# A change to a kernel

A Trainium2 kernel in Tile. Each change is traced through the code before it is run; then its result is given, and at the end why.

## The inputs

From the reference program:

~~~python
D_MODEL = 1024
BATCH = 1
SEQ = 512
DEPTH = 2
N_MIXERS = 4
HEAD_DIM = 64
ROPE_THETA = 500000.0
ROT_DIM = HEAD_DIM // 4
Q_BLOCK = 128
A_HEADS = 16
A_KV_HEADS = 4
A_WINDOW = 128
B_HEADS = 16
B_Q_RANK = 384
B_KV_RANK = 256
B_NOPE = 64
B_ROPE = 32
B_V = 64
C_HEADS = 16
C_KV_HEADS = 4
C_CMP_LEN = 32
C_CMP_STRIDE = 16
C_CMP_HIDDEN = 128
C_SEL_LEN = 64
C_N_SEL = 16
C_WINDOW = 512
D_HEADS = 8
D_SUB = 64
M_GROUPS = 4
M_PER_GROUP = 8
M_EXPERTS = M_GROUPS * M_PER_GROUP
M_TOPK = 2
M_HIDDEN = 512
LN_EPS = 1e-5
RMS_EPS = 1e-6
CTX_LEN = 256
GRID_W = 64
EPS = 1e-6
NEG_INF = -1e30
GLA_HEADS = 6
GLA_DK = 32
GLA_DV = 64
GLA_LOWRANK = 16
GLA_TAU = 16.0
GLA_CHUNK = 16
ROPE_BASE = 10000.0
SC_WIDTH = 256
SC_GROUPS = 4
NA_HEADS = 6
NA_DH = 64
NA_WIN_ROWS = 8
NA_WIN_COLS = 16
FFN_DIM = 2816
GLA_QK = GLA_HEADS * GLA_DK
GLA_V = GLA_HEADS * GLA_DV
NA_W = NA_HEADS * NA_DH
MIX_WIDTH = GLA_V + SC_WIDTH + NA_W
_drawn_inputs = setup_inputs
def setup_inputs(seed=0):
    out = dict(first_inputs(seed))
    for name, value in second_inputs(seed + 1).items():
        if name != "x":
            out[name + "_2"] = value
    return out
def setup_inputs(seed=0):
    import zlib
    import numpy as np
    out = dict(_drawn_inputs(seed))
    spreads = {}
    factors = {'a_sinks': 6.532,
     'b_q_norm': 8.0,
     'b_kv_norm': 7.293,
     'gla_wg2_fw_2': 2.717,
     'gla_bg_fw_2': 8.0,
     'gla_wg2_bw_2': 2.858,
     'gla_bg_bw_2': 8.0,
     'gla_norm_g_2': 6.408,
     'sc_conv_b_2': 8.0,
     'na_rpb_2': 64.0,
     'ffn_conv_b_2': 7.059,
     'norm_ffn_g_2': 2.954}
    for name, (base, spread) in spreads.items():
        noise = np.random.default_rng([zlib.crc32(name.encode()), seed]).standard_normal(out[name].shape)
        drawn = base * np.exp(spread * noise) if base else spread * noise
        out[name] = jnp.asarray(drawn.astype(out[name].dtype))
    for name, factor in factors.items():
        out[name] = (out[name] * factor).astype(out[name].dtype)
    return out
~~~

## The kernel

This version passes the check below. Parts that the changes do not touch are left out, as marked.

~~~python
import copy
from contextlib import ExitStack, contextmanager, nullcontext
import numpy as np
import concourse.bass as bass
import concourse.tile as tile
import concourse.bacc as bacc
from concourse import mybir
from concourse.bass_utils import run_bass_kernel_spmd
F32 = mybir.dt.float32
F32R = mybir.dt.float32r
BF16 = mybir.dt.bfloat16
I32 = mybir.dt.int32
# ... lines 13 to 16 left out
PSUM = bass.MemoryType.PSUM
NEG = -1e30
def shape_constants():
# ... lines 20 to 33 left out
    def rope(half, rot):
# ... lines 35 to 38 left out
        pk = lambda a: a.reshape(4, 128, rot).transpose(1, 0, 2).reshape(128, 4 * rot)
# ... lines 40 to 46 left out
    pk = lambda a: a.reshape(4, 128, -1).transpose(1, 0, 2).reshape(128, -1)
# ... lines 48 to 62 left out
    for nm, b, lo in (("na0", 0, 0), ("na1", 1, 8), ("na3", 3, 33)):
# ... lines 64 to 78 left out
CONST_N = [0] * 5
for _k, _v in CONSTS.items():
    _g = 0 if _k == "ident" else 2 if _k in SECOND else 3 if _k in MOE else 4 if _k in MLA else 1
    CONST_AT[_k] = (_g, CONST_N[_g], _v.shape[1])
    CONST_N[_g] += _v.shape[1]
def packed_constants(g):
    return np.ascontiguousarray(np.concatenate([v for k, v in CONSTS.items() if CONST_AT[k][0] == g], 1))
def bcast_rows(ap, n, parts=128):
    return bass.AP(tensor=ap.tensor, offset=ap.offset, ap=[[0, parts], [1, n]])
class Net:
    def __init__(self, nc, tc, ins, ctx):
        self.nc, self.tc, self.ins = nc, tc, ins
        self.side, self.banks = "left", {}
        self.cst = {}
        self.load_consts(self.pool(ctx, "consts", 1), 0)
        self.ident = self.c("ident")
# ... lines 95 to 108 stand in the diff
    def load_consts(self, pool, g):
        self.cst[g] = pool.tile([128, CONST_N[g]], F32, name=f"cst{g}")
        self.nc.sync.dma_start(self.cst[g], self.ins[f"consts{g}"])
        if g == 2:
            self.andm = pool.tile([128, 4, 128], I32, name="andm")
            self.nc.sync.dma_start(self.andm, self.ins["masks"].rearrange("p (d i) -> p d i", d=4))
    def c(self, name):
        g, o, n = CONST_AT[name]
        return self.cst[g][:, o:o + n]
    def dma(self, out, src):
        with self.tc.high_priority() if self.side == "right" else nullcontext():
# ... lines 120 to 129 stand in the diff
            raw = self.granule([128, step, n])
            self.dma(raw[:, :k1 - k0], src[:, k0:k1])
            hi, lo = self.split_granule(raw, k1 - k0)
            his += [hi[:, k] for k in range(k1 - k0)]
            los += [lo[:, k] for k in range(k1 - k0)]
        return his, los
    def split_granule(self, raw, n):
# ... lines 137 to 148 stand in the diff
                self.whp = self.pool(es, "whp", whp)
            self.lp = self.pool(es, "lp", 2)
            yield
    def split(self, hi, lo, src):
        self.nc.scalar.copy(hi, src)
        self.nc.vector.tensor_tensor(lo, src, hi.bitcast(F32), op=ALU.subtract)
    def mm3(self, ps, ah, al, bh, bl, start, stop):
        mm = self.nc.tensor.matmul
        mm(ps, ah, bh, start=start, stop=False)
        mm(ps, ah, bl, start=False, stop=False)
        mm(ps, al, bh, start=False, stop=stop)
# ... lines 160 to 171 left out
    def dense_tok(self, aT, w, tiles, kc, n, tag="mm"):
        for t in tiles:
            ps = self.bank(tag, [128, n])
            s = slice(t * 128, t * 128 + 128)
            for k in range(kc):
                self.mm3(ps, aT[0][:, k, s], aT[1][:, k, s], w[0][k], w[1][k], k == 0, k == kc - 1)
            yield t, ps
# ... lines 179 to 185 left out
        for _ in range(3):
# ... lines 187 to 191 left out
    def ln_params(self, i, k):
        nc = self.nc
        gb = [self.granule([128, 1024]) for _ in range(2)]
        for t, nm in zip(gb, ("ln_g", "ln_b")):
            nc.sync.dma_start(t, bcast_rows(self.ins[nm][i, k], 1024))
        return gb
    def layer_norm(self, out, r, gb):
        nc = self.nc
        st = self.sp.tile([128, 2, 6], F32, name="ln_st")
        mv = self.sp.tile([128, 2], F32, name="ln_mv")
        for a in range(2):
            nc.vector.bn_stats(st[:, a], r[:, 512 * a:512 * a + 512])
        nc.vector.bn_aggr(mv, st)
        y = self.rstd(mv[:, 1:2], 1e-5)
        nb = self.sp.tile([128, 1], F32, name="ln_nb")
        nc.vector.scalar_tensor_tensor(nb, mv[:, 0:1], -1.0, y, op0=ALU.mult, op1=ALU.mult)
        nc.scalar.activation(out, r, AF.Identity, scale=y, bias=nb)
        nc.vector.tensor_tensor(out, out, gb[0], op=ALU.mult)
        nc.vector.tensor_tensor(out, out, gb[1], op=ALU.add)
    def rope_half(self, out, src, cos, sin, nh, rot, off):
        nc = self.nc
        h = rot // 2
        ta = self.sp.tile([128, nh, rot], F32, name="rp_a", tag=f"rp_a{nh}_{rot}")
        tb = self.sp.tile([128, nh, rot], F32, name="rp_b", tag=f"rp_b{nh}_{rot}")
        bc = lambda a: a[:, None, :].to_broadcast([128, nh, a.shape[1]])
        nc.vector.tensor_tensor(ta, src[:, :, off:off + rot], bc(cos), op=ALU.mult)
        nc.vector.tensor_tensor(tb[:, :, :h], src[:, :, off + h:off + rot], bc(sin[:, :h]), op=ALU.mult)
# ... lines 219 to 237 stand in the diff
            kd = self.sp.tile([128, 4, 2, 64], F32, name="kd")
            pk = ps[:, :256].rearrange("p (h d) -> p h d", d=64)
            nc.scalar.copy(kd[:, :, 0, 16:], pk[:, :, 16:])
            self.rope_half(kd[:, :, 0], pk, tab("cosA", t, 16), tab("sinA", t, 16), 4, 16, 0)
            nc.scalar.copy(v[:, t], ps[:, 256:])
# ... lines 243 to 246 left out
            nc.scalar.copy(kT[:, :, t * 128:t * 128 + 128], tp)
        def q_slice(s):
            w = self.load_w(wsl(512 * s))
            qT = self.lp.tile([128, 4, 512], F32, name="qT")
# ... lines 251 to 260 left out
        def attend(s, qT, t):
            for hk in range(2):
                kv = 2 * s + hk
                k0 = max(0, t * 128 - 128)
                nk = t * 128 + 128 - k0
                mask = self.c("maskA")[:, 256 - nk:]
                pm = self.lp.tile([128, 4, 256], F32, name="pm")
                mx = self.sp.tile([128, 4], F32, name="mx")
                for g in range(4):
                    sc = self.bank("sc")
                    r = slice(64 * (g % 2), 64 * (g % 2) + 64)
                    nc.tensor.matmul(sc[:, :nk], qT[r, 2 * hk + g // 2, t * 128:t * 128 + 128],
                                     kT[r, kv, k0:k0 + nk], start=True, stop=True)
                    nc.vector.tensor_tensor_reduce(pm[:, g, :nk], sc[:, :nk], mask, 1.0, NEG, ALU.add, ALU.max,
                                                   accum_out=mx[:, g:g + 1])
# ... lines 276 to 289 stand in the diff
        nm, den, r = sm("sx_n"), sm("sx_d"), sm("sx_r")
        if sink is None:
            nc.vector.tensor_scalar(nm, mx, -scale, None, op0=ALU.mult)
        else:
# ... lines 294 to 296 left out
            es = sm("sx_e")
            nc.vector.tensor_tensor(es, sink, m, op=ALU.subtract)
            nc.scalar.activation(es, es, AF.Exp)
        for g in range(nh):
            nc.scalar.activation(pm[:, g, :nk], pm[:, g, :nk], AF.Exp, bias=nm[:, g:g + 1], scale=scale,
                                 accum_out=den[:, g:g + 1])
        if sink is not None:
            nc.vector.tensor_tensor(den, den, es, op=ALU.add)
# ... lines 305 to 311 stand in the diff
        for c in range(ncn):
            tp = self.bank("tp", [128, 4, 128])
            for g in range(nh):
                nc.tensor.transpose(tp[:, g], pm[:, g, 128 * c:128 * c + 128], self.ident)
            pT = self.lp.tile([128, 4, 128], F32, name="pT", bufs=2)
            (nc.scalar.copy if c % 2 else nc.vector.tensor_copy)(pT[:, :nh], tp[:, :nh])
            for g in range(nh):
# ... lines 319 to 355 stand in the diff
            for t, ps in self.dense_tok(xT, w, range(4), 8, n):
                ss = self.sp.tile([128, 1], F32, name="ss")
                cn = self.lp.tile([128, 384], F32, name="cn")
# ... lines 359 to 362 left out
                if kn == 2:
                    pk = ps[:, 256:288].rearrange("p (h d) -> p h d", h=1)
                    self.rope_half(kr[:, t:t + 1], pk, tab("cosB", t, 32), tab("sinB", t, 32), 1, 32, 0)
                tp = self.bank("tp", [128, 4, 128])
                for k in range(kn):
                    nc.tensor.transpose(tp[:, k], cn[:, 128 * k:128 * k + 128], self.ident)
                for k in range(kn):
                    o = (slice(None), k0 + k, slice(t * 128, t * 128 + 128))
                    g = gains[:, k0 + k:k0 + k + 1]
# ... lines 372 to 380 stand in the diff
                nc.tensor.transpose(tp[:96, h], src[:, h], self.ident)
# ... lines 382 to 396 stand in the diff
                pq = ps.rearrange("p (h d) -> p h d", d=96)
                q = self.sp.tile([128, 4, 96], F32, name="qB")
# ... lines 399 to 406 stand in the diff
                    mask = self.c("maskB")[:, 512 - nk:]
                    pm = self.lp.tile([128, 2, 512], F32, name="pmB")
                    mx = self.sp.tile([128, 2], F32, name="mxB")
                    for g in range(2):
                        sc = self.bank("sc")
                        nc.tensor.matmul(sc[:, :nk], qT[a][:, g, t * 128:t * 128 + 128], kT[a][:, g, :nk], start=True,
                                         stop=True)
# ... lines 414 to 430 stand in the diff
        nc, ins, tc = self.nc, self.ins, self.tc
        sm = lambda shape, nm, dt=F32: self.sp.tile(shape, dt, name=nm, tag=nm, bufs=1)
        V = nc.vector
        wr = self.lp.tile([128, 8, 36], F32, name="wr", bufs=1)
# ... lines 435 to 438 left out
        for t in range(4):
            xT = self.lp.tile([128, 8, 128], F32, name="xTr", tag="xg")
# ... lines 441 to 451 left out
        def first_max(src, n, iota, out, mx):
            V.tensor_reduce(mx, src, axis=AX.X, op=ALU.max)
            key = sm([128, 4, n], f"key{n}")
# ... lines 455 to 481 left out
        first = True
        for t in range(5):
            for u in range(min(t + 1, 4)):
                lhs = self.c("before") if u == t else self.c("ones")
                nc.tensor.matmul(pr[:, t], lhs, M[:, u], start=first, stop=t == 4 and u == 3, skip_group_check=True)
                first = False
# ... lines 488 to 514 left out
        for nm, m in (("idx1", M1), ("idx2", M2)):
# ... lines 516 to 537 left out
        def expert(xg, wg, wu, wd, y):
# ... lines 539 to 548 left out
            hT = self.lp.tile([128, 4, 64], F32, name="hT")
            V.tensor_copy(hT, tp)
            py = self.bank("mm")
            for k in range(4):
                for h in range(2):
                    nc.tensor.matmul(py[64 * h:64 * h + 64], hT[:, k], wd[k][:, 512 * h:512 * h + 512], start=k == 0,
                                     stop=k == 3)
            nc.scalar.copy(y, py)
        def stream(shape):
            self.nstream += 1
            if self.nstream % 14 < 4:
                return self.granule(shape)
            return self.lp.tile(shape, F32, name="wx", tag="wx", bufs=10)
        self.nstream = -1
        w_g, w_u, w_d = ins["moe_w_gate"][i], ins["moe_w_up"][i], ins["moe_w_down"][i]
        for p in range(16):
            xg = gather(rkm[:, :, 2 * p:2 * p + 2], 2)
            for j in range(2):
                e = 2 * p + j
                ws = []
                for src, kk in ((w_g, 8), (w_u, 8), (w_d, 4)):
                    parts = []
                    for h in range(4):
                        w = stream([128, kk // 4, 4096 // kk])
                        nc.sync.dma_start(w, src[e].rearrange("(p k) f -> p k f", k=kk)[:, h * kk // 4:(h + 1) * kk // 4])
                        parts += [w[:, k] for k in range(kk // 4)]
# ... lines 575 to 583 left out
        with tc.For_i(0, n_over, 1):
# ... lines 585 to 597 left out
            fi, ws = sm([128, 1], "fi"), []
            for src, kk in ((ins["moe_w_gate"], 8), (ins["moe_w_up"], 8), (ins["moe_w_down"], 4)):
                parts = []
# ... lines 601 to 620 left out
        alpha = 4 ** 0.25
        lnp = self.ln_params(i, 1)
        for t in range(4):
            ys = []
            for k in range(2):
                y = stream([128, 1024])
                nc.gpsimd.indirect_dma_start(out=y, out_offset=None, in_=y_rows,
                                             in_offset=bass.IndirectOffsetOnAxis(ap=idx[k][:, t:t + 1], axis=0))
                ys.append(y)
            r = ys[0]
            nc.scalar.activation(r, r, AF.Copy, scale=W1[:, t:t + 1])
# ... lines 632 to 641 stand in the diff
            for r, nm in enumerate(("c_2", "c_ctx_2")):
# ... lines 643 to 645 left out
            sT = lp.tile([128, 8, 32], F32, name="sT")
            nc.vector.memset(sT, 0.0)
            nc.scalar.activation(sT[:, :, :2], cc, AF.Silu)
            for l in range(2):
                w = ins["w_ada_2"][l].rearrange("(p k) n -> p k n", k=8)
                for b in range(3):
# ... lines 652 to 662 left out
                    row = lp.tile([128, 512], F32, name="row")
                    cols = [slice(c, c + 512) for c in range(2048 * b, 2048 * b + 2048, 512)]
                    for q, c in enumerate(cols):
                        nc.sync.dma_start(row[32 * q:32 * q + 32], bcast_rows(ins["b_ada_2"][l, c], 512, 32))
                    nc.vector.tensor_tensor(row, ps, row, op=ALU.add)
                    for q, c in enumerate(cols):
                        nc.sync.dma_start(self.mod[l, :, c], row[32 * q:32 * q + 2])
    PCAT = dict(mix=(0, 0), ffn=(0, 8), cw0=(0, 16), cw1=(0, 60), cw2=(1, 0), cb=(1, 44), sw0=(1, 88), sw1=(1, 90),
                sw2=(1, 92), sb=(1, 94), gla=(1, 96))
# ... lines 672 to 677 stand in the diff
            nc.vector.memset(pr, 0.0)
            cw, sw = ins["ffn_conv_w_2"][l], ins["sc_conv_w_2"][l]
            for nm, src in (("mix", ins["norm_mix_g_2"][l]), ("ffn", ins["norm_ffn_g_2"][l]), ("cw0", cw[0]), ("cw1", cw[1]),
# ... lines 681 to 683 left out
                nc.sync.dma_start(pr[a:a + src.shape[0] // 128, q], rows(src))
# ... lines 685 to 711 left out
    def pc(self, nm, k=0, n=1):
        q, o = self.PCAT[nm]
        return self.pcol[:, q, o + k:o + k + n]
    def modulated(self, pool, xs, st, which):
        nc = self.nc
        T = 128 * len(xs)
        xh = pool.tile([128, 8, T], F32R, name="xTh", tag="xTh")
        xl = pool.tile([128, 8, T], F32R, name="xTl", tag="xTl")
        for t, x in enumerate(xs):
            y = self.token_rstd(x)
            for g in range(2):
# ... lines 723 to 727 left out
                u = self.t2k([128, 4, 128])
                for k in range(4):
                    scale, shift = (self.mcol[:, st, v, 4 * g + k:4 * g + k + 1] for v in (which + 1, which))
# ... lines 731 to 734 left out
                s = (slice(None), slice(4 * g, 4 * g + 4), slice(t * 128, t * 128 + 128))
# ... lines 736 to 742 stand in the diff
        mv = self.sp.tile([128, 2], F32, name="ln_mv")
        for a in range(2):
            nc.vector.bn_stats(st[:, a], x[:, 512 * a:512 * a + 512])
        nc.vector.bn_aggr(mv, st)
        ms = self.sp.tile([128, 1], F32, name="ms")
        nc.vector.scalar_tensor_tensor(ms, mv[:, 0:1], mv[:, 0:1], mv[:, 1:2], op0=ALU.mult, op1=ALU.add)
        return self.rstd(ms, 1e-6)
    def w_cols(self, src, c0, n):
        return self.load_w(src[:, c0:c0 + n].rearrange("(k p) n -> p k n", p=128))
    def dense_T(self, w, c, aT, T, n=128):
        ps = self.bank("mm")[:n, :T]
# ... lines 754 to 758 left out
        nc.scalar.activation(out, src, AF.Identity, scale=w1, bias=b)
        nc.vector.scalar_tensor_tensor(out[:, 1:], src[:, :T - 1], w0, out[:, 1:], op0=ALU.mult, op1=ALU.add)
        nc.vector.scalar_tensor_tensor(out[:, :T - 1], src[:, 1:], w2, out[:, :T - 1], op0=ALU.mult, op1=ALU.add)
    def mixer(self, l, st, xs=None, src=None, dst=None):
        nc, ins = self.nc, self.ins
        lat = st == 0
        last = not lat and dst is None
# ... lines 766 to 777 stand in the diff
                self.ends = self.gp.tile([128, 1728 if lat else 192], F32, name="ends", bufs=1)
                self.sfin = self.ends[:, :192].rearrange("p (b e) -> p b e", b=3)
                if lat:
# ... lines 781 to 783 left out
                with ExitStack() as e3:
                    xp = self.pool(e3, "xTp", 1)
                    self.lp = self.pool(e3, "lp", 2)
                    if lat:
                        xT = self.modulated(xp, xs, st, 0)
                    else:
                        with ExitStack() as e4:
# ... lines 791 to 796 stand in the diff
                    self.in_rest(l, w_in, xT, T, lat, last)
                with ExitStack() as e3:
                    self.lp = self.pool(e3, "lp", 2)
                    if lat:
                        self.na(l)
                    elif not last:
                        self.ctx_attention(T)
                    if not last:
                        self.gla_norm(T)
                if not lat:
                    for o, a in ((0, self.sfin), (192, self.kcT), (960, self.cv)):
                        n = a.shape[1] * a.shape[2]
                        nc.sync.dma_start(self.ctx_out[l][:, o:o + n].rearrange("p (a b) -> p a b", a=a.shape[1]), a)
            if last:
                return
            with ExitStack() as e2:
# ... lines 813 to 825 stand in the diff
        xs = [xp.tile([128, 1024], F32, name=f"xc{t}") for t in range(src.shape[0] // 128)]
        for t, x in enumerate(xs):
            self.nc.sync.dma_start(x, src[128 * t:128 * t + 128])
        return xs
# ... lines 830 to 860 stand in the diff
        g6 = lambda nm, shape, dt=F32: self.g6.tile(shape, dt, name=nm, tag="g6")
        O = self.OFF
        self.qk, self.vv, self.z = (g6(nm, [128, nt, 384]) for nm in ("qk", "vv", "z"))
        w2 = self.sp.tile([33, 384], F32, name="w2", bufs=1)
        V.memset(w2, 0.0)
        for d, nm in enumerate(("fw", "bw")):
# ... lines 867 to 891 left out
        for t, ps in self.dense_tok(xT, w, range(nt), 8, 384):
            ta = self.t2k([128, 12, 32])
            tb = self.t2k([128, 12, 16, 2])
            cs = self.c("cosC")[:, 32 * t:32 * t + 32][:, None, :].to_broadcast([128, 12, 32])
# ... lines 896 to 903 left out
        for t, ps in self.dense_tok(xT, w, range(nt), 8, 416):
# ... lines 905 to 910 left out
    def in_rest(self, l, w_in, xT, T, lat, last):
# ... lines 912 to 922 left out
        def chunks(c0, n):
            step = 256 if lat else 128
# ... lines 925 to 932 left out
        for j, ps in chunks(O["nav"], 384):
# ... lines 934 to 939 left out
        for j, ps in chunks(O["nak"], 384):
# ... lines 941 to 944 left out
        for j, ps in chunks(O["naq"], 384):
            nc.scalar.activation(grid(self.nqT[:, j]), psg(ps), AF.Copy, scale=0.125)
        self.rT = g6("rT", [128, 3, T])
        for j, ps in chunks(O["r"], 384):
            nc.scalar.activation(self.rT[:, j], ps, AF.Silu)
        hold = {}
        for c, ps in chunks(O["b"], 768):
# ... lines 952 to 1065 left out
    def gla(self, l, T, lat, last):
# ... lines 1067 to 1107 left out
        X = self.gp.tile([128, 3, nch, 64], F32, name="X", bufs=1)
# ... lines 1109 to 1138 left out
        for rows, b, o in ((slice(0, 128), 0, 0), (slice(0, 64), 1, 0), (slice(64, 128), 1, 1), (slice(0, 128), 2, 1)):
            nc.gpsimd.tensor_copy(dn[rows, b], se[rows, b, o:o + nch])
        for t in range(nt):
# ... lines 1142 to 1156 left out
            def inter(po, g):
                for n in range(4):
                    for a in range(g, 12, 4):
                        j = 4 * t + n if a < 6 else nch - 1 - 4 * t - n
                        if state(j - 1) is not None:
                            cols = slice(32 * n, 32 * n + 32)
                            rows = slice(32 * g, 32 * g + 32)
                            nc.tensor.matmul(out(po, a)[:, cols], state(j - 1)[rows, a // 4], qdT[rows, t, a // 4, cols],
                                             start=False, stop=False, skip_group_check=True)
            oT = self.cat[:, 0:3, 128 * t:128 * t + 128]
            po = self.bank("po", [128, 3, 128])
# ... lines 1168 to 1175 left out
            po = self.bank("po", [128, 3, 128])
# ... lines 1177 to 1181 left out
    def gla_norm(self, T):
        nc, V = self.nc, self.nc.vector
        nt = T // 128
        oT = self.cat[:, 0:3]
# ... lines 1186 to 1200 left out
        for j in range(3):
            ps = self.bank("sc")
            nc.tensor.matmul(ps[:, :T], self.c("spread6")[:6, 128 * j:128 * j + 128], rT[:, :T], start=True, stop=True)
            V.scalar_tensor_tensor(oT[:, j], oT[:, j], self.pc("gla"), ps[:, :T], op0=ALU.mult, op1=ALU.mult)
            V.tensor_tensor(oT[:, j], oT[:, j], self.rT[:, j], op=ALU.mult)
    def ffn(self, l, st, xs=None, rows=None):
        nc, V, ins = self.nc, self.nc.vector, self.ins
        lat = st == 0
        nt = 4 if lat else 2
# ... lines 1210 to 1247 stand in the diff
                        i = 22 * h + j
                        self.conv3(f, up[h], self.pc("cw0", i), self.pc("cw1", i), self.pc("cw2", i), self.pc("cb", i), T)
                        y.append(f)
                    nc.scalar.activation(y[0], y[0], AF.Silu)
                    V.tensor_tensor(y[0], y[0], y[1], op=ALU.mult)
# ... lines 1253 to 1278 stand in the diff
                    z = b.pool(e3, "z", 1).tile([128, 1024], F32, name="z")
                    nc.gpsimd.memset(z, 0.0)
                    for r in range(2048, 3072, 128):
                        nc.gpsimd.dma_start(y_rows[r:r + 128], z)
                def first():
                    b.ada()
                    b.columns(0)
                    b.mixer(0, 1, src=ins["ctx_2"][0], dst=xc)
                def then():
# ... lines 1288 to 1301 stand in the diff
                    y = self.token_rstd(xs[t])
                    o = self.lp.tile([128, 1024], F32, name="fo")
                    nc.vector.scalar_tensor_tensor(o, xs[t], y, g, op0=ALU.mult, op1=ALU.mult)
                    nc.sync.dma_start(out[128 * t:128 * t + 128], o)
INPUTS = ["x", "a_w_in", "a_sinks", "a_w_o", "b_w_down", "b_q_norm", "b_kv_norm", "b_w_uq", "b_w_ukv", "b_w_o",
          "moe_w_group", "moe_w_expert", "moe_w_gate", "moe_w_up", "moe_w_down", "ln_g", "ln_b",
          "c_2", "ctx_2", "c_ctx_2", "w_ada_2", "b_ada_2", "norm_mix_g_2", "norm_ffn_g_2", "w_in_2", "gla_wg2_fw_2",
          "gla_bg_fw_2", "gla_wg2_bw_2", "gla_bg_bw_2", "gla_norm_g_2", "sc_conv_w_2", "sc_conv_b_2", "na_rpb_2",
          "w_out_2", "ffn_w_up_2", "ffn_conv_w_2", "ffn_conv_b_2", "ffn_w_down_2", "final_norm_g_2"]
def kernel(**inputs):
# ... lines 1312 to 1315 left out
    ins = {n: nc.dram_tensor(f"in_{n}", a.shape, mybir.dt.from_np(a.dtype), kind="ExternalInput").ap()
           for n, a in arrays.items()}
# ... lines 1318 to 1322 left out
~~~

## The check

Each version is built for the chip and then run in the instruction-level simulator with its race detector on. The run must end, and the outputs must be finite and agree with the reference within bounds. A version can fail by a data race, a semaphore race, a deadlock, NaN or inf, wrong values, a read of memory that it has not written, or a refusal by the build. The simulator fills memory that was never written with NaN and refuses most reads of bytes that still belong to an earlier tile. Tile gives a tile its slot at its first write; tiles of one tag take their slots in the order in which the code first writes them, while other ready work may be reordered; a deadlock over slots is found when the kernel is built.

## Change 1, to the kernel above

~~~diff
--- before.py
+++ after.py
@@ -95,14 +95,16 @@
         self.hp = self.pool(ctx, "hp", 1)
         self.wp = self.pool(ctx, "wp", 4)
         self.dp = self.pool(ctx, "dp", 1, space=bass.MemoryType.DRAM)
-    def beside(self, ctx):
+    def beside(self):
         b = copy.copy(self)
         b.side = "right"
         b.banks = {t: (a, 1) for a, ts in (("a", "mm sc tp ua"), ("b", "po ub dn")) for t in ts.split()}
-        b.pp = b.pool(ctx, "bpp", 1, space=PSUM)
         return b
     def pool(self, es, name, bufs, **kw):
         return es.enter_context(self.tc.tile_pool(name=name, bufs=bufs, side=self.side, reuse_waits="tile", **kw))
+    def new_x(self):
+        x = self.hp.tile([128, 4, 1024], F32, name="x", tag="x")
+        return [x[:, t] for t in range(4)]
     def bank(self, tag, shape=(128, 512)):
         tag, bufs = self.banks.get(tag, (tag, 2))
         return self.pp.tile(list(shape), F32, name=tag, tag=tag, bufs=bufs)
@@ -120,10 +122,10 @@
             self.nc.sync.dma_start(out, src)
     def granule(self, shape):
         return self.wp.tile(shape, F32, name="w", tag="w")
-    def load_w(self, src):
+    def load_w(self, src, size=1024):
         nc = self.nc
         _, kc, n = src.shape
-        step = max(1, min(kc, 1024 // n))
+        step = max(1, min(kc, size // n))
         his, los = [], []
         for k0 in range(0, kc, step):
             k1 = min(kc, k0 + step)
@@ -137,12 +139,13 @@
         hi, lo = (self.whp.tile(list(raw.shape), F32R, name=f"w{a}", tag=f"w{a}") for a in "hl")
         self.split(hi[:, :n], lo[:, :n], raw[:, :n])
         return hi, lo
+    def psum(self, es, **banks):
+        if self.side == "left":
+            self.banks = {t: (t, n) for t, n in banks.items()}
+        self.pp = self.pool(es, "pp", 2, space=PSUM)
     @contextmanager
-    def phase(self, whp=8, banks={}):
+    def stage(self, whp=0):
         with ExitStack() as es:
-            if self.side == "left":
-                self.banks = {t: (t, n) for t, n in banks.items()}
-                self.pp = self.pool(es, "pp", 2, space=PSUM)
             self.php = self.pool(es, "php", 1)
             self.sp = self.pool(es, "sp", 2)
             if whp:
@@ -219,19 +222,23 @@
         nc.vector.tensor_tensor(tb[:, :, h:], src[:, :, off:off + h], bc(sin[:, h:]), op=ALU.mult)
         nc.vector.tensor_tensor(out[:, :, off:off + rot], ta, tb, op=ALU.add)
     def swa(self, xt):
-        with self.phase(whp=6, banks=dict(sc=1, po=1)):
-            self.load_consts(self.php, 1)
-            return self._swa(xt)
-    def _swa(self, xt):
+        with ExitStack() as es:
+            self.psum(es, po=1)
+            oT = self.pool(es, "oT", 1).tile([128, 8, 512], F32, name="oT")
+            with self.stage(whp=5):
+                self.load_consts(self.php, 1)
+                self._swa(xt, oT)
+            with self.stage(whp=8):
+                return self.out_proj(oT, self.ins["a_w_o"][0], 0, lambda t: xt[t], lambda: xt)
+    def _swa(self, xt, oT):
         nc, ins = self.nc, self.ins
         xT = self.transpose_in(xt, 512)
-        w_in, w_o = ins["a_w_in"][0], ins["a_w_o"][0]
+        w_in = ins["a_w_in"][0]
         wsl = lambda c0: w_in[:, c0:c0 + 512].rearrange("(k p) n -> p k n", p=128)
         sinks = self.sp.tile([128, 16], F32, name="sinks", bufs=1)
         nc.sync.dma_start(sinks, bcast_rows(ins["a_sinks"][0], 16))
         kT = self.php.tile([128, 4, 512], F32, name="kT", tag="att_k")
         v = self.php.tile([128, 4, 256], F32, name="v", tag="att_v")
-        oT = [self.php.tile([128, 8, 512], F32R, name=f"oT{a}", tag=f"xT{a}") for a in "hl"]
         tab = lambda nm, t, r: self.c(nm)[:, t * r:t * r + r]
         w = self.load_w(wsl(1024))
         for t, ps in self.dense_tok(xT, w, range(4), 8, 512):
@@ -276,14 +283,13 @@
                 h0 = 4 * kv
                 self.sink_softmax(pm, mx, 4, nk, 0.125, sinks[:, h0:h0 + 4])
                 self.pv(pm, 4, nk, lambda g, c: v[:, (k0 + 128 * c) // 128, 64 * kv:64 * kv + 64],
-                        [(oT, 2 * kv, slice(t * 128, t * 128 + 128)), (oT, 2 * kv + 1, slice(t * 128, t * 128 + 128))])
+                        oT[:, 2 * kv:2 * kv + 2, t * 128:t * 128 + 128])
         qT0 = q_slice(0)
         qT1 = q_slice(1)
         for t in range(4):
             attend(0, qT0, t)
         for t in range(4):
             attend(1, qT1, t)
-        return self.out_proj(oT, w_o, xt, (0, 0))
     def sink_softmax(self, pm, mx, nh, nk, scale, sink=None):
         nc = self.nc
         sm = lambda nm: self.sp.tile([128, nh], F32, name=nm, tag=f"{nm}{nh}")
@@ -305,7 +311,7 @@
         nc.vector.reciprocal(r, den)
         for g in range(nh):
             nc.vector.tensor_scalar(pm[:, g, :nk], pm[:, g, :nk], r[:, g:g + 1], None, op0=ALU.mult)
-    def pv(self, pm, nh, nk, v_of, outs):
+    def pv(self, pm, nh, nk, v_of, out):
         nc = self.nc
         ncn = nk // 128
         po = self.bank("po", [128, nh // 2, 128])
@@ -319,37 +325,58 @@
                 q = 64 * (g % 2)
                 nc.tensor.matmul(po[q:q + 64, g // 2], v_of(g, c), pT[:, g], start=c == 0 and g < 2, stop=c == ncn - 1,
                                  skip_group_check=True)
-        for p, (o, k, cols) in enumerate(outs):
-            self.split(o[0][:, k, cols], o[1][:, k, cols], po[:, p])
-    def out_proj(self, oT, w_o, xt, lnp):
+        nc.scalar.copy(out, po)
+    def out_proj(self, oT, w_o, i, x_in, x_out):
         nc = self.nc
-        alpha = 4 ** 0.25
-        for s in range(4):
-            c = slice(256 * s, 256 * s + 256)
-            w = self.load_w(w_o[:, c].rearrange("(k p) n -> p k n", p=128))
-            for t, ps in self.dense_tok(oT, w, range(4), 8, 256):
-                nc.vector.scalar_tensor_tensor(xt[t][:, c], xt[t][:, c], alpha, ps, op0=ALU.mult, op1=ALU.add)
-        lnp = self.ln_params(*lnp)
-        for t in range(4):
-            self.layer_norm(xt[t], xt[t], lnp)
-        return xt
+        ws = [self.w_cols(w_o, c, 512) for c in (0, 512)]
+        lnp = self.ln_params(i, 0)
+        parts = self.token_parts(oT)
+        xs = x_out()
+        for t, x in enumerate(xs):
+            src = x_in(t)
+            for s, w in enumerate(ws):
+                ps = self.bank("mm")
+                for k in range(8):
+                    self.mm3(ps, parts[t][0][:, k], parts[t][1][:, k], w[0][k], w[1][k], k == 0, k == 7)
+                c = slice(512 * s, 512 * s + 512)
+                nc.vector.scalar_tensor_tensor(x[:, c], src[:, c], 4 ** 0.25, ps, op0=ALU.mult, op1=ALU.add)
+            self.layer_norm(x, x, lnp)
+        return xs
+    def token_parts(self, aT):
+        parts = []
+        for t in range(aT.shape[2] // 128):
+            parts.append([self.lp.tile([128, 8, 128], F32R, name=f"c{a}", bufs=aT.shape[2] // 128) for a in "hl"])
+            self.split(*parts[t], aT[:, :, 128 * t:128 * t + 128])
+        return parts
+    def reload(self, t):
+        x = self.lp.tile([128, 1024], F32, name="xin", bufs=4)
+        self.nc.sync.dma_start(x, self.xd[128 * t:128 * t + 128])
+        return x
     def mla(self, xt):
-        with self.phase(whp=4, banks=dict(sc=1, po=1)):
-            self.load_consts(self.php, 4)
-            return self._mla(xt)
-    def _mla(self, xt):
+        with ExitStack() as es:
+            self.psum(es, sc=1, po=1)
+            with ExitStack() as e2:
+                cp = self.pool(e2, "cT", 1)
+                self.load_consts(cp, 4)
+                cT = [cp.tile([128, 5, 512], F32R, name=f"cT{a}") for a in "hl"]
+                kr = cp.tile([128, 4, 32], F32, name="kr")
+                with self.stage(whp=4):
+                    self.mla_down(xt, cT, kr)
+                with self.stage(whp=3):
+                    oT = self.hp.tile([128, 8, 512], F32, name="oT", tag="x")
+                    self.mla_heads(cT, kr, oT)
+            with self.stage(whp=8):
+                return self.out_proj(oT, self.ins["b_w_o"][0], 1, self.reload, self.new_x)
+    def mla_down(self, xt, cT, kr):
         nc, ins = self.nc, self.ins
         xT = self.transpose_in(xt, 512)
-        w_d, w_uq, w_ukv = ins["b_w_down"][0], ins["b_w_uq"][0], ins["b_w_ukv"][0]
+        w_d = ins["b_w_down"][0]
         col = lambda nm, n: ins[nm][0].rearrange("(k p) -> p k", p=128)
         gains = self.sp.tile([128, 5], F32, name="gains", bufs=1)
         with nc.allow_non_contiguous_dma(reason="a few gains"):
             nc.sync.dma_start(gains[:, 0:3], col("b_q_norm", 3))
             nc.sync.dma_start(gains[:, 3:5], col("b_kv_norm", 2))
         tab = lambda nm, t, r: self.c(nm)[:, t * r:t * r + r]
-        cT = [self.php.tile([128, 5, 512], F32R, name=f"cT{a}", tag=f"cT{a}") for a in "hl"]
-        v = self.php.tile([128, 4, 1024], F32, name="vB")
-        kr = self.php.tile([128, 4, 32], F32, name="kr")
         for c0, n, k0, kn in ((0, 384, 0, 3), (384, 288, 3, 2)):
             w = self.load_w(w_d[:, c0:c0 + n].rearrange("(k p) n -> p k n", p=128))
             d = 128 * kn
@@ -372,9 +399,12 @@
                     nc.scalar.activation(cT[0][o], tp[:, k], AF.Copy, scale=g)
                     nc.vector.scalar_tensor_tensor(cT[1][o], tp[:, k], g, cT[0][o].bitcast(F32), op0=ALU.mult,
                                                    op1=ALU.subtract)
+    def mla_heads(self, cT, kr, oT):
+        nc, ins = self.nc, self.ins
+        w_uq, w_ukv = ins["b_w_uq"][0], ins["b_w_ukv"][0]
+        tab = lambda nm, t, r: self.c(nm)[:, t * r:t * r + r]
         cq = [a[:, 0:3] for a in cT]
         ckv = [a[:, 3:5] for a in cT]
-        oT = [self.php.tile([128, 8, 512], F32R, name=f"oT{a}", tag=f"xT{a}") for a in "hl"]
         def heads_T(src, dst, t):
             tp = self.bank("tp", [128, 4, 128])
             for h in range(4):
@@ -382,15 +412,16 @@
             for a in range(2):
                 nc.scalar.copy(dst[a][:, :, t * 128:t * 128 + 128], tp[:96, 2 * a:2 * a + 2])
         def project(s):
-            qT = [self.lp.tile([96, 2, 512], F32, name="qTB", bufs=4) for _ in range(2)]
-            kT = [self.lp.tile([96, 2, 512], F32, name="kTB", bufs=4) for _ in range(2)]
+            qT = [self.lp.tile([96, 2, 512], F32, name="qTB", bufs=3) for _ in range(2)]
+            kT = [self.lp.tile([96, 2, 512], F32, name="kTB", bufs=3) for _ in range(2)]
+            v = self.lp.tile([128, 4, 256], F32, name="vB")
             w = self.load_w(w_ukv[:, 512 * s:512 * s + 512].rearrange("(k p) n -> p k n", p=128))
             for t, ps in self.dense_tok(ckv, w, range(4), 2, 512):
                 pk = ps.rearrange("p (h d) -> p h d", d=128)
                 kk = self.sp.tile([128, 4, 96], F32, name="kk")
                 nc.vector.tensor_copy(kk[:, :, :64], pk[:, :, :64])
                 nc.vector.tensor_copy(kk[:, :, 64:], kr[:, t:t + 1].to_broadcast([128, 4, 32]))
-                nc.scalar.copy(v[:, t, 256 * s:256 * s + 256].rearrange("p (h d) -> p h d", d=64), pk[:, :, 64:])
+                nc.scalar.copy(v[:, t].rearrange("p (h d) -> p h d", d=64), pk[:, :, 64:])
                 heads_T(kk, kT, t)
             w = self.load_w(w_uq[:, 384 * s:384 * s + 384].rearrange("(k p) n -> p k n", p=128))
             for t, ps in self.dense_tok(cq, w, range(4), 3, 384):
@@ -399,8 +430,8 @@
                 nc.scalar.copy(q[:, :, :64], pq[:, :, :64])
                 self.rope_half(q, pq, tab("cosB", t, 32), tab("sinB", t, 32), 4, 32, 64)
                 heads_T(q, qT, t)
-            return qT, kT
-        def attend(s, qT, kT):
+            return qT, kT, v
+        def attend(s, qT, kT, v):
             for a in range(2):
                 for t in range(4):
                     nk = 128 * t + 128
@@ -414,17 +445,16 @@
                         nc.vector.tensor_tensor_reduce(pm[:, g, :nk], sc[:, :nk], mask, 1.0, NEG, ALU.add, ALU.max,
                                                        accum_out=mx[:, g:g + 1])
                     self.sink_softmax(pm, mx, 2, nk, 96 ** -0.5)
-                    h0 = 64 * (4 * s + 2 * a)
-                    self.pv(pm, 2, nk, lambda g, c: v[:, c, h0 + 64 * g:h0 + 64 * g + 64],
-                            [(oT, 2 * s + a, slice(t * 128, t * 128 + 128))])
+                    self.pv(pm, 2, nk, lambda g, c: v[:, c, 128 * a + 64 * g:128 * a + 64 * g + 64],
+                            oT[:, 2 * s + a:2 * s + a + 1, t * 128:t * 128 + 128])
         qk = [project(0)]
         for s in range(4):
             if s < 3:
                 qk.append(project(s + 1))
             attend(s, *qk[s])
-        return self.out_proj(oT, ins["b_w_o"][0], xt, (1, 0))
     def moe(self, i, xt, y_rows, meanwhile):
-        with self.phase(whp=0):
+        with ExitStack() as es, self.stage():
+            self.psum(es)
             self.load_consts(self.php, 3)
             self._moe(i, xt, y_rows, meanwhile)
     def _moe(self, i, xt, y_rows, meanwhile):
@@ -632,10 +662,12 @@
             V.scalar_tensor_tensor(r, xt[t], alpha, r, op0=ALU.mult, op1=ALU.add)
             V.scalar_tensor_tensor(r, ys[1], W2[:, t:t + 1], r, op0=ALU.mult, op1=ALU.add)
             self.layer_norm(xt[t], r, lnp)
+            nc.sync.dma_start(self.xd[128 * t:128 * t + 128], xt[t])
     OFF = dict(qk=0, v=384, r=800, b=1184, c=1440, xh=1696, naq=1952, nak=2336, nav=2720)
     def ada(self):
         nc, ins = self.nc, self.ins
         with ExitStack() as es:
+            self.psum(es)
             wp = self.pool(es, "adw", 4)
             lp = self.pool(es, "adp", 1)
             cc = lp.tile([128, 8, 2], F32, name="cc")
@@ -672,6 +704,7 @@
     def columns(self, l):
         nc, ins = self.nc, self.ins
         with ExitStack() as es:
+            self.psum(es)
             sp = self.pool(es, "clp", 1)
             pr = sp.tile([128, 2, 128], F32, name="prow")
             rows = lambda ap: ap.rearrange("(a p) -> a p", p=128)
@@ -736,7 +769,7 @@
                 self.split(xh[s], xl[s], u)
         return xh, xl
     def t2k(self, shape):
-        return self.lp.tile(shape, F32, name="t2k", tag="t2k", bufs=4)
+        return self.lp.tile(shape, F32, name="t2k", tag="t2k", bufs=4 if self.side == "left" else 3)
     def token_rstd(self, x):
         nc = self.nc
         st = self.sp.tile([128, 2, 6], F32, name="ln_st")
@@ -766,12 +799,10 @@
         T = 512 if lat else 256
         w_in = ins["w_in_2"][l]
         with ExitStack() as es:
-            if lat:
-                self.banks = {}
-                self.pp = self.pool(es, "pp", 2, space=PSUM)
+            self.psum(es)
             self.sp = self.pool(es, "sp", 2)
             self.load_columns(self.sp, l)
-            self.cat = None if last else self.pool(es, "cat", 1).tile([128, 8, T], F32, name="cat")
+            cp = self.hp if lat else self.pool(es, "cat", 1)
             with ExitStack() as e2:
                 self.g6 = self.pool(e2, "g6", 8 if lat else 6)
                 self.gp = self.pool(e2, "gp", 2)
@@ -791,6 +822,7 @@
                             xT = self.modulated(xp, self.rows_in(e4, src), st, 0)
                         self.wp = self.pool(e3, "bw", 2)
                     self.whp = self.pool(e3, "whp", 4 if lat else 2)
+                    self.cat = None if last else cp.tile([128, 8, T], F32, name="cat", tag="x")
                     self.in_heads(l, w_in, xT, T, lat, last)
                     self.gla_gates(l, T)
                     self.gla(l, T, lat, last)
@@ -813,13 +845,12 @@
                 if lat:
                     self.whp = self.pool(e2, "whp", 8)
                     self.lp = self.pool(e2, "lp", 2)
-                    self.add_gated(xs, ins["w_out_2"][l], l, st)
-                    return
+                    return self.add_gated(self.reload, self.new_x, ins["w_out_2"][l], l, st)
                 xs = self.rows_in(e2, src)
                 self.wp = self.pool(e2, "bw", 2)
                 self.whp = self.pool(e2, "whp", 2)
                 self.lp = self.pool(e2, "lp", 1)
-                self.add_gated(xs, ins["w_out_2"][l], l, st)
+                self.add_gated(lambda t: xs[t], lambda: xs, ins["w_out_2"][l], l, st)
                 self.rows_out(dst, xs)
     def rows_in(self, es, src):
         xp = self.pool(es, "xp", 1)
@@ -830,31 +861,28 @@
     def rows_out(self, dst, xs):
         for t, x in enumerate(xs):
             self.nc.sync.dma_start(dst[128 * t:128 * t + 128], x)
-    def add_gated(self, xs, w_src, l, st):
+    def add_gated(self, x_in, x_out, w_src, l, st):
         nc = self.nc
         g = self.lp.tile([128, 1024], F32, name="grow", bufs=1)
         nc.sync.dma_start(g, bcast_rows(self.mod[l, st, 2048:3072], 1024))
-        parts = {}
-        def product(t, c, n, w):
-            if t not in parts:
-                parts[t] = [self.lp.tile([128, 8, 128], F32R, name=f"c{a}", bufs=2) for a in "hl"]
-                self.split(*parts[t], self.cat[:, :, 128 * t:128 * t + 128])
+        lat = st == 0
+        n = 512 if lat else 256
+        ws = {}
+        if lat:
+            ws = {c: self.w_cols(w_src, c, n) for c in range(0, 1024, n)}
+        parts = self.token_parts(self.cat)
+        xs, src = x_out(), [x_in(t) for t in range(len(parts))]
+        todo = [(t, c) for t in range(len(parts)) for c in range(0, 1024, n)]
+        for t, c in todo if lat else sorted(todo, key=lambda a: a[1]):
+            if c not in ws:
+                ws = {c: self.w_cols(w_src, c, n)}
             ps = self.bank("mm")[:, :n]
             for k in range(8):
-                self.mm3(ps, parts[t][0][:, k], parts[t][1][:, k], w[0][k], w[1][k], k == 0, k == 7)
+                self.mm3(ps, parts[t][0][:, k], parts[t][1][:, k], ws[c][0][k], ws[c][1][k], k == 0, k == 7)
             y = self.t2k([128, n])
             nc.vector.tensor_tensor(y, ps, g[:, c:c + n], op=ALU.mult)
-            nc.vector.tensor_tensor(xs[t][:, c:c + n], xs[t][:, c:c + n], y, op=ALU.add)
-        if len(xs) == 4:
-            ws = [self.w_cols(w_src, c, 512) for c in (0, 512)]
-            for t in range(4):
-                for s in range(2):
-                    product(t, 512 * s, 512, ws[s])
-        else:
-            for c in range(0, 1024, 256):
-                w = self.w_cols(w_src, c, 256)
-                for t in range(len(xs)):
-                    product(t, c, 256, w)
+            nc.vector.tensor_tensor(xs[t][:, c:c + n], src[t][:, c:c + n], y, op=ALU.add)
+        return xs
     def in_heads(self, l, w_in, xT, T, lat, last):
         nc, V = self.nc, self.nc.vector
         nt = T // 128
@@ -1210,38 +1238,37 @@
         T = 128 * nt
         w_up, w_dn = ins["ffn_w_up_2"][l], ins["ffn_w_down_2"][l]
         with ExitStack() as es:
-            if lat:
-                self.pp = self.pool(es, "pp", 2, space=PSUM)
+            self.psum(es)
             php = self.pool(es, "php", 1)
             self.sp = self.pool(es, "sp", 2)
             self.load_columns(self.sp, l)
             if not lat:
                 xs = self.rows_in(es, rows)
                 self.wp = self.pool(es, "bw", 3)
-            self.whp = self.pool(es, "whp", 6 if lat else 2)
+            self.whp = self.pool(es, "whp", 6 if lat else 3)
             self.lp = self.pool(es, "lp", 2)
             xT = self.modulated(php, xs, st, 2)
             grow = php.tile([128, 1024], F32, name="grow")
             nc.sync.dma_start(grow, bcast_rows(self.mod[l, st, 5120:6144], 1024))
-            size = 8 if lat else 4
+            size, kn = (8, 4) if lat else (4, 2)
             for g0 in range(0, 22, size):
                 G = min(size, 22 - g0)
                 gT = [php.tile([128, size, T], F32R, name=f"gT{a}", tag=f"gT{a}") for a in "hl"]
                 for j in range(g0, g0 + G):
                     ws = []
-                    for kh in range(2):
-                        raw = self.granule([128, 4, 256])
+                    for k0 in range(0, 8, kn):
+                        raw = self.granule([128, kn, 256])
                         for h in range(2):
                             c = 2816 * h + 128 * j
                             self.dma(raw[:, :, 128 * h:128 * h + 128],
-                                     w_up[512 * kh:512 * kh + 512, c:c + 128].rearrange("(k p) n -> p k n", p=128))
-                        ws.append(self.split_granule(raw, 4))
+                                     w_up[128 * k0:128 * (k0 + kn), c:c + 128].rearrange("(k p) n -> p k n", p=128))
+                        ws.append(self.split_granule(raw, kn))
                     up = [self.bank(t)[:, :T] for t in ("ua", "ub")]
                     for k in range(8):
-                        hi, lo = ws[k // 4]
+                        hi, lo = ws[k // kn]
                         for h in range(2):
                             cs = slice(128 * h, 128 * h + 128)
-                            self.mm3(up[h], hi[:, k % 4, cs], lo[:, k % 4, cs], xT[0][:, k], xT[1][:, k], k == 0, k == 7)
+                            self.mm3(up[h], hi[:, k % kn, cs], lo[:, k % kn, cs], xT[0][:, k], xT[1][:, k], k == 0, k == 7)
                     y = []
                     for h in range(2):
                         f = self.lp.tile([128, T], F32, name="cv", tag=f"cv{h}")
@@ -1253,26 +1280,29 @@
                     self.split(gT[0][:, j - g0], gT[1][:, j - g0], y[0])
                 for s in range(4):
                     c = slice(256 * s, 256 * s + 256)
-                    w = self.load_w(w_dn[128 * g0:128 * (g0 + G), c].rearrange("(k p) n -> p k n", p=128))
+                    w = self.load_w(w_dn[128 * g0:128 * (g0 + G), c].rearrange("(k p) n -> p k n", p=128), 256 * kn)
                     for t, ps in self.dense_tok(gT, w, range(nt), G, 256, tag="dn"):
                         yg = self.t2k([128, 256])
                         V.tensor_tensor(yg, ps, grow[:, c], op=ALU.mult)
                         V.tensor_tensor(xs[t][:, c], xs[t][:, c], yg, op=ALU.add)
             if not lat:
                 self.rows_out(rows, xs)
+            elif l == 0:
+                self.rows_out(self.xd, xs)
     def whole(self, out):
         nc, ins = self.nc, self.ins
-        xs = [self.hp.tile([128, 1024], F32, name=f"x{t}") for t in range(4)]
+        xs = self.new_x()
         for t in range(4):
             nc.sync.dma_start(xs[t], ins["x"][0, 128 * t:128 * t + 128])
         y_rows = self.dp.tile([3072, 1024], F32, name="y_rows")
         self.mod = self.dp.tile([2, 2, 6144], F32, name="mod")
         self.cols = self.dp.tile([2, 128, 320], F32, name="cols")
         self.ctx_out = self.dp.tile([2, 128, 1728], F32, name="ctx_out")
+        self.xd = self.dp.tile([512, 1024], F32, name="xd")
         xc = self.dp.tile([256, 1024], F32, name="xctx")
         with ExitStack() as es:
             with ExitStack() as e2:
-                b = self.beside(e2)
+                b = self.beside()
                 self.load_consts(b.pool(es, "bp", 1), 2)
                 b.andm = self.andm
                 with ExitStack() as e3:
@@ -1288,14 +1318,14 @@
                     b.ffn(0, 1, rows=xc)
                     b.columns(1)
                     b.mixer(1, 1, src=xc)
-                self.swa(xs)
+                xs = self.swa(xs)
                 self.moe(0, xs, y_rows, first)
-                self.mla(xs)
+                xs = self.mla(xs)
                 self.moe(1, xs, y_rows, then)
             for l in range(2):
-                self.mixer(l, 0, xs)
+                xs = self.mixer(l, 0, xs)
                 self.ffn(l, 0, xs)
-            with self.phase(whp=0):
+            with ExitStack() as es, self.stage():
                 g = self.php.tile([128, 1024], F32, name="fg")
                 nc.sync.dma_start(g, bcast_rows(ins["final_norm_g_2"], 1024))
                 for t in range(4):
~~~

### Trace

1. The diff in order.
- `beside` drops `bpp`; `psum` opens `pp` per phase and sets `banks` only on the left side.
- `new_x`: one `hp` tile, tag "x", [128,4,1024] F32, 16 KiB. `mla` takes `oT`, and the latent mixer `cat`, from the same tag.
- `load_w` gains `size`. `phase` becomes `stage`.
- `swa`: `oT` is F32 in its own pool, `_swa` has whp=5, and `out_proj` runs in a second stage with whp=8.
- `pv` ends in one `scalar.copy(out, po)`.
- `out_proj`, `token_parts`, `reload`: all weights resident, 4+4 part tiles, 4 `xin` tiles.
- `mla` splits into `mla_down` and `mla_heads`; `qTB` and `kTB` go from 4 to 3 buffers; `vB` becomes per project.
- `moe` and the latent `ffn` (l=0) write `xd`. `t2k` has 3 buffers on the right. `add_gated` is rewritten.
- The context `ffn` uses 2-row granules and whp=3.

2. PSUM counts. `swa`: mm 2, tp 2, sc 2, po 1 = 7 of 8, with no right-side pool open, since `b.psum` is called only inside `ada`, `columns`, `mixer` and `ffn`, which run under `moe`. `mla`: mm 2, tp 2, sc 1, po 1 = 6. The right side holds tags a and b with one buffer each. The latent `ffn` adds no tag. All fit.

3. New operands. `pv` copies `po` [128, nh//2, 128] into `oT[:, 2*kv:2*kv+2, ...]` (nh=4) or `oT[:, 2*s+a:2*s+a+1, ...]` (nh=2): shapes agree, and ScalarE may read PSUM. The `split` in `token_parts` takes [128,8,128] on both sides.

4. Does slot "x" hold a cycle? In `mla`, the old x is last read by `transpose_in` and the `xd` stores, all written before `oT`'s first write. In `out_proj`, `parts = self.token_parts(oT)` stands before `xs = x_out()`, with four buffers for four tiles, so `oT` is released first. For `cat`, `modulated` reads xs before `cat` is written, and `token_parts(self.cat)` precedes `x_out()`. It closes on that order.

5. Who writes `xd` before `reload`? `moe(0)` stores four blocks before `mla`; `moe(1)` before `mixer(0,0)`; `ffn(0)` by `elif l == 0` before `mixer(1,0)`. All 512 rows are covered, and Tile tracks the tile's accesses.

6. `out_proj` weights: 8×512 with step 1024//512 = 2 gives four tiles per half, eight for two halves, against whp=8. Raw granules pass through four slots, then `ln_params` keeps two. No blockage.

7. Context `ffn`: four `split_granule` calls against three buffers. Does the fourth block for ever? Its slot needs `ws[0]`, whose readers are the matmuls with k=0 and 1 into `up[0]` and `up[1]`. Those need only `ws[0]`, `xT` and banks a and b, which the previous `conv3` frees. They run, the slot opens, and the fourth is written. `load_w(..., 512)` gives at most two granules of the three. Closed. Whether the right-side `t2k` ever needs four live tiles cannot be settled, as those users are left out.

8. `project` and `attend`. `qTB` and `kTB` have three slots each; each project takes two of each. The code order is project(0), project(1), attend(0), project(2), attend(1). Slots of `kTB` after project(0): kT0[0] in slot 0, kT0[1] in slot 1. In project(1), kT1[0] takes slot 2, and kT1[1] needs a fourth. The first possible release is kT0[0], whose readers are the score matmuls of attend(0) with a=0, t=0 to 3, all written after project(1). The question is whether these can run ahead of the blocked copy.

9. Run project(1). `heads_T(kk, kT, 0)` takes a "tp" bank, transposes four heads, copies `dst[0]`, and stops at the copy to `dst[1]`. That bank stays held, because the stopped copy is one of its readers. t=1 takes the second "tp" bank and is held likewise. t=2 needs a third; "tp" has two (`self.banks` names only sc and po). Tiles of a tag get first writes in code order, so every later "tp" tile stands behind t=2's.

10. Run attend(0), a=0, as far as it goes. Its q, k and v come from project(0) and are complete. t=0: two scores pass through the single "sc" bank into `pmB` slot 0. t=1: the same into `pmB` slot 1. `lp` has two buffers and `pmB` sets no other count. t=2: the first score may be written into "sc", but its `tensor_tensor_reduce` writes a third `pmB` tile, which needs t=0's released. Readers of that tile include `nc.tensor.transpose(tp[:, g], pm[:, g, 128 * c:...])` in `pv`, which writes a "tp" tile.

11. That "tp" tile stands behind project(1)'s t=2 and later ones from step 9. The ring: kT1[1] waits for kT0[0]; kT0[0] waits for the scores of t=2 and 3; those wait for a `pmB` slot; that waits for `pv`'s transposes; those wait for "tp"; "tp" waits for the copies into kT1[1]. Reordering other work does not open it: "sc" is full with t=2's first score, and nothing else frees a "tp" bank.

12. Check of the base count: with four buffers, project(1) fits beside project(0), and project(2) waits only for readers in attend(0), already written earlier. The ring therefore comes from the count of three. `vB`, with two buffers, would wait in the same legal way.

13. Remaining places: `add_gated` for the context keeps c as the outer order by a stable sort, with two live granules against whp=2. The inner `es` in `whole` only rebinds a name. Neither adds a fault.

14. Weighing: the ring in step 11 depends on fixed counts, not on timing, and slot allocation settles it before any simulated instruction, so it comes ahead of anything at run time. The forecast is a deadlock over slots in `mla_heads`, found when the kernel is built.

Verdict before the run: it deadlocks (chance of passing: 7 in 100).

### Result

The version deadlocked.

~~~text
DeadlockException: Deadlock detected!
Tile w_13762 (needed by I-13763, InstDMACopy from kernel.py::122) is waiting for a slot of tag 'w' (without tag= or offset=, a tile's tag is its name) of pool 'bw' (bufs=3); all of that tag's slots are held by w_13741, w_13748, w_13755.
Tile kTB_8547 (needed by I-8572, InstTensorCopy from kernel.py::413) is waiting for a slot of tag 'kTB' (without tag= or offset=, a tile's tag is its name) of pool 'lp' (bufs=3); all of that tag's slots are held by kTB_8351, kTB_8352, kTB_8546.
Tile tp_8602 (needed by I-8603, InstMatmult from kernel.py::411) is waiting for a slot of tag 'tp' (without tag= or offset=, a tile's tag is its name) of pool 'pp' (bufs=2); all of that tag's slots are held by tp_8566, tp_8584.
Tile kk_9049 (needed by I-9051, InstTensorCopy from kernel.py::423) is waiting for a slot of tag 'kk' (without tag= or offset=, a tile's tag is its name) of pool 'sp' (bufs=2); all of that tag's slots are held by kk_8598, kk_8616.
Tile qB_8699 (needed by I-8700, InstTensorCopy from kernel.py::430) is waiting for a slot of tag 'qB' (without tag= or offset=, a tile's tag is its name) of pool 'sp' (bufs=2); all of that tag's slots are held by qB_8649, qB_8674.
Tile mm_9042 (needed by I-9043, InstMatmult from kernel.py::160) is waiting for a slot of tag 'mm' (without tag= or offset=, a tile's tag is its name) of pool 'pp' (bufs=2); all of that tag's slots are held by mm_8689, mm_8714.
Tile wh_9525 (needed by I-9527, InstTensorCopy from kernel.py::156) is waiting for a slot of tag 'wh' (without tag= or offset=, a tile's tag is its name) of pool 'whp' (bufs=3); all of that tag's slots are held by wh_9038, wh_9116, wh_9122.
Tile sc_8803 (needed by I-8804, InstMatmult from kernel.py::443) is waiting for a slot of tag 'sc' (without tag= or offset=, a tile's tag is its name) of pool 'pp' (bufs=1); all of that tag's slots are held by sc_8800.
[cut]
~~~

## Trying a fix

Steps 8 to 11 found this fault. `kTB_8547` is kT1[1]; its slots are held by `kTB_8351`, `kTB_8352` and `kTB_8546`. `tp_8602` stands behind `tp_8566` and `tp_8584`. The repair puts the `a=0` readers before project(1), keeping three buffers.

~~~diff
--- before.py
+++ after.py
@@ -432,6 +432,6 @@
                 heads_T(q, qT, t)
             return qT, kT, v
-        def attend(s, qT, kT, v):
-            for a in range(2):
+        def attend(s, pairs, qT, kT, v):
+            for a in pairs:
                 for t in range(4):
                     nk = 128 * t + 128
@@ -450,7 +450,8 @@
         qk = [project(0)]
         for s in range(4):
+            attend(s, (0,), *qk[s])
             if s < 3:
                 qk.append(project(s + 1))
-            attend(s, *qk[s])
+            attend(s, (1,), *qk[s])
     def moe(self, i, xt, y_rows, meanwhile):
         with ExitStack() as es, self.stage():
~~~

Each second `kTB` or `qTB` tile of project(s+1) now waits for the first tile of project(s), whose readers are already written; the first takes a slot whose readers are older still. `vB` also closes with two. No space is added. The main risk is a second ring hidden by this one: the `bw` line of the message is read as work waiting behind `mla`, but the message is cut and part of that side is left out. Chance of passing: 82 in 100.

The patched version passed the check.

The run confirms that the ring is gone with three buffers per tag, and that no second one was behind it, in `bw` or elsewhere; the patched version was not run on a chip. The patch cures the fault. It gives up some overlap: in `project(s + 1)` the copies into the second `qTB` and `kTB` tiles wait for the `a=0` half of `attend(s)`. No hunk of the change is taken back. The printed code shows no other place to mend.

## Why change 1 failed

Tiles of one tag are first written in code order, and a slot is freed only when its tile's last access is done. A writer that runs one stage ahead may therefore wait only for readers that need nothing queued behind it. The first half of the rule comes from the check's statement. Before the change, `bufs=4` held both projects at once, so no tile of `project(s + 1)` needed a reader written after it.

On a chip. The build stops while the instructions are being ordered, so no program exists and nothing reaches a chip.

The trace in hindsight. Steps 8 to 11 decided it. The message confirms the `kTB`, `tp` and `sc` holders; the `pmB` link is not in the printed part, which is cut.

The counts in step 2 hold: `self.psum(es, po=1)` gives 7 for `swa`, and `self.psum(es, sc=1, po=1)` gives 6 for `mla`, both with no right-side PSUM pool open. The step gives no count for `moe`, so for that phase "All fit" was not shown there; the patched version, which leaves those pools alone, was built and passed. The same run bears out step 7 on the context `ffn` and settles its open point: the three-slot `bw` and `whp` pools and the right-side `t2k` are unchanged in it and do not deadlock. The `w_13762` wait was thus no separate ring.

To carry over. When a change lowers `bufs` of a tag whose tiles are written one stage ahead of their readers, count the tiles live across both stages, then follow which shared tags the blocked writer holds that the readers need.
